# A change to a kernel

A Trainium2 kernel in Tile. Each change is traced through the code before it is run; then its result is given, and at the end why.

## The inputs

From the reference program:

~~~python
D_MODEL = 1024
BATCH = 1
SEQ = 256
DEPTH = 2
N_MEM = 256
N_MIXERS = 2
N_S5 = (DEPTH + 1) // 2
N_RET = DEPTH // 2
S5_GROUP = 16
S5_GROUPS = D_MODEL // S5_GROUP
S5_STATE = 64
DT_MIN = 1e-3
DT_MAX = 1e-1
RET_HEADS = 4
RET_QK_DIM = D_MODEL // RET_HEADS
RET_V_DIM = 2 * RET_QK_DIM
RET_VALUE_WIDTH = RET_HEADS * RET_V_DIM
RET_IN_WIDTH = 2 * D_MODEL + 2 * RET_VALUE_WIDTH
RET_CHUNK = 128
ROPE_BASE = 10000.0
XATTN_HEADS = 4
XATTN_DIM = D_MODEL // XATTN_HEADS
D_FF = 2816
MACARON_WEIGHT = 0.5
EPS = 1e-6
kernel_name = "hybrid_s5_retention_macaron_memxattn"
~~~

The reference program's inputs, by name, type and shape:

~~~text
x: float32 [1, 256, 1024]
mem: float32 [1, 256, 1024]
positions: int32 [1, 256]
norm_gains: float32 [2, 4, 1024]
mem_norm: float32 [1024]
final_norm: float32 [1024]
ffn1_w_in: float32 [2, 1024, 5632]
ffn1_w_out: float32 [2, 2816, 1024]
ffn2_w_in: float32 [2, 1024, 5632]
ffn2_w_out: float32 [2, 2816, 1024]
s5_lam_re: float32 [1, 64, 64]
s5_lam_im: float32 [1, 64, 64]
s5_log_dt: float32 [1, 64]
s5_b_re: float32 [1, 64, 64, 16]
s5_b_im: float32 [1, 64, 64, 16]
s5_c_re: float32 [1, 64, 16, 64]
s5_c_im: float32 [1, 64, 16, 64]
s5_d: float32 [1, 1024]
s5_w_glu: float32 [1, 1024, 2048]
ret_w_in: float32 [1, 1024, 6144]
ret_w_out: float32 [1, 2048, 1024]
xattn_w_q: float32 [2, 1024, 1024]
xattn_w_kv: float32 [2, 1024, 2048]
xattn_w_o: float32 [2, 1024, 1024]
~~~

## The kernel

This version passes the check below. Parts that the changes do not touch are left out, as marked.

~~~python
from contextlib import ExitStack
import numpy as np
import concourse.bass as bass
import concourse.tile as tile
from concourse import mybir
from concourse.masks import make_identity
from concourse._compat import with_exitstack
F32 = mybir.dt.float32
F32R = mybir.dt.float32r
BF16 = mybir.dt.bfloat16
I32 = mybir.dt.int32
AF = mybir.ActivationFunctionType
ALU = mybir.AluOpType
AX = mybir.AxisListType
P = 128
D = 1024
SEQ = 256
DFF = 2816
NB = DFF // 256
KFF = DFF // 128
# ... lines 21 to 30 left out
class Stream:
    def __init__(self, nc, raw_pool, w_pool, plan):
        self.nc, self.raw_pool, self.w_pool, self.plan = nc, raw_pool, w_pool, plan
        self.n_dma = self.n_split = self.n_get = 0
        self.raw, self.parts = {}, {}
        self.raw_open, self.w_open = [], []
        self.index = {c[0]: i for i, c in enumerate(plan)}
        self.t = 0.0
        self.eta, self.last_eta = {}, 0.0
        self.limit = None
        self.held = None
        self.cap = RAW_BUFS
        self.frozen = False
    def pump(self, splits=99, upto=-1):
        while True:
            moved = False
            if self.n_dma < len(self.plan) and len(self.raw_open) < self.cap and not self.frozen:
                key, src, dims, split = self.plan[self.n_dma]
                t = self.raw_pool.tile([P, 1024], F32, tag="raw", name="raw")
# ... lines 50 to 59 left out
                self.raw[self.n_dma] = t
                self.last_eta = max(self.last_eta, self.t) + 1.5
                self.eta[self.n_dma] = self.last_eta + 2.2
                self.raw_open.append(self.n_dma)
                self.n_dma += 1
                moved = True
            if self.n_split < self.n_dma:
# ... lines 67 to 70 left out
                elif len(self.w_open) < W_BUFS and splits > 0 and (i <= upto or self.t >= self.eta[i]) \
                        and (i <= upto or self.limit is None or i < self.index[self.limit]):
                    splits -= 1
                    hi = self.w_pool.tile([P, 1024], F32R, tag="wh", name="wh")
                    lo = self.w_pool.tile([P, 1024], F32R, tag="wl", name="wl")
                    raw = self.raw.pop(i)
                    self.nc.scalar.copy(hi, raw)
                    if self.held is None:
                        self.nc.vector.tensor_sub(lo, raw, hi.bitcast(F32))
                    else:
                        self.held.append((lo, raw, hi))
                    self.raw_open.remove(i)
                    self.parts[i] = (hi, lo)
                    self.w_open.append(i)
# ... lines 85 to 89 left out
        self.held = []
    def release(self, n=99):
        for lo, raw, hi in self.held[:n]:
            self.nc.vector.tensor_sub(lo, raw, hi.bitcast(F32))
        self.held = self.held[n:] if n < 99 else None
    def other(self, us):
        self.last_eta = max(self.last_eta, self.t) + us
    def get(self, key):
        i = self.index[key]
        if self.n_split <= i:
            self.pump(upto=i)
        assert i < (self.n_split if self.plan[i][3] else self.n_dma), (key, self.plan[self.n_split][0])
        return self.parts[i] if self.plan[i][3] else self.raw[i]
    def tick(self):
        self.pump(1)
    def done(self, key):
        i = self.index[key]
        if self.plan[i][3]:
            del self.parts[i]
            self.w_open.remove(i)
        else:
            del self.raw[i]
# ... lines 112 to 118 stand in the diff
    nc = tc.nc
    pe, act, dve, pool = nc.tensor, nc.scalar, nc.vector, nc.gpsimd
    cpool = ctx.enter_context(tc.tile_pool(name="cpool", bufs=1))
    big = ctx.enter_context(tc.tile_pool(name="big", bufs=1))
    raw_pool = ctx.enter_context(tc.tile_pool(name="rawp", bufs=RAW_BUFS))
    w_pool = ctx.enter_context(tc.tile_pool(name="wp", bufs=W_BUFS))
    sm = ctx.enter_context(tc.tile_pool(name="sm", bufs=2))
# ... lines 126 to 128 left out
    def acc(name="acc"):
        return ps_acc.tile([P, 512], F32, tag="acc", name=name)
# ... lines 131 to 137 left out
    def plan_in(key, w, width):
        v = w.rearrange("(k p) (s f) -> p k s f", p=P, s=2)
        for b in range(width // 256):
            for c in range(4):
                plan.append(((key, b, c), v[:, 2 * c:2 * c + 2, :, b * 256:(b + 1) * 256], (2, 2, 256), True))
    def plan_cols(key, w, c0, n, kk):
        v = w.rearrange("(k p) f -> p k f", p=P)
        for c in range(8 // kk):
            plan.append(((key, c), v[:, kk * c:kk * c + kk, c0:c0 + n], (kk, n), True))
    def plan_rows(key, w, order=None):
        for k in order or range(w.shape[0] // P):
            plan.append(((key, k), w[k * P:(k + 1) * P, :], (1024,), True))
# ... lines 150 to 153 left out
    def plan_kv(l, unit):
        w = I["xattn_w_kv"][l]
        if unit < 4:
            plan_cols(("kv", l, unit), w, unit * 256, 256, 4)
        else:
            plan_cols(("kv", l, unit), w, D + (unit - 4) * 512, 512, 2)
    def plan_tab(name, tab, q):
        plan.append(((name, q), tab[q], (1024,), False))
# ... lines 162 to 175 left out
    plan_in("glu", I["s5_w_glu"][0], D)
# ... lines 177 to 180 left out
    for h in range(4):
        plan_cols(("rv", h), rw, 2 * D + h * 512, 512, 2)
    for h in range(4):
        plan_cols(("rq", h), rw, h * 256, 256, 4)
        plan_cols(("rk", h), rw, D + h * 256, 256, 4)
    for h in range(4):
        plan_cols(("rg", h), rw, 4 * D + h * 512, 512, 2)
# ... lines 188 to 196 left out
    x = big.tile([P, 2, D], F32, tag="x", name="x")
    def mm(o, a, b, start, stop):
        ws.t += 0.216 if b.free_size() > 256 else 0.109
        pe.matmul(o, lhsT=a, rhs=b, start=start, stop=stop)
# ... lines 201 to 206 left out
    def run(o, pairs, first=True, last=True):
        n = len(pairs)
        for i, (a, b) in enumerate(pairs):
            mm(o, a, b, first and i == 0, last and i == n - 1)
    bg = []
    def bg_step():
        while bg:
            try:
                next(bg[0])
                return
            except StopIteration:
                bg.pop(0)
    def bg_flush():
        while bg:
            bg_step()
    rstd = {}
    def rsqrt(ms, n, name, more=None):
# ... lines 224 to 226 left out
        if more is None:
# ... lines 228 to 232 left out
    def mean_sq(src, ss):
        junk = sm.tile([P, D], BF16, tag="junk", name="junk", bufs=1)
        act.activation(junk[:, 0:src.shape[-1]], src, AF.Square, scale=1.0 / 32.0, accum_out=ss)
    def ssq(src, parts=1):
        ss = sm.tile([P, 2], F32, tag="ss", name="ss", bufs=4)
        for i in range(parts):
            n = D // parts
# ... lines 240 to 243 left out
    def transposes(src, g, xt, tt, halves=(0, 1)):
        split_all(xt, turned(src, g, tt, halves))
    def turned(src, g, tt, halves=(0, 1)):
        tmps = []
        for half in halves:
# ... lines 249 to 252 left out
            tmp = sm.tile([P, 4, P], F32, tag="t512", name="t512", bufs=2)
            gb = g[:, half * 4:half * 4 + 4].unsqueeze(2).to_broadcast([P, 4, P])
            dve.tensor_tensor(out=tmp, in0=pt, in1=gb, op=ALU.mult)
            tmps.append((tmp, (slice(None), slice(half * 4, half * 4 + 4), slice(tt * P, tt * P + P))))
        return tmps
    def split_all(xt, tmps):
# ... lines 259 to 266 stand in the diff
    class Norm:
        def __init__(self, n):
            self.n = n
            self.xt = None
            self.r = {}
            self.done = set()
        def stat(self, tt):
            self.r[tt] = ssq(x[:, tt, :], 1 + tt)
        def T(self, tt):
            if self.xt is None:
                self.xt = new_xt()
            if tt not in self.done:
                self.done.add(tt)
                transposes(x[:, tt, :], gain(self.n), self.xt, tt)
    def out_proj(keys, lhs, c, nxt, mids=None, tail=TAIL, tmids=None, rest=()):
        banks = [[acc() for _ in range(2)] for _ in range(2)]
        n = len(keys)
        def part(i, tt, halves=(0, 1)):
            wh, wl = ws.get(keys[i])
            a, b = lhs(i, tt)
            for h in halves:
                w = slice(h * 512, h * 512 + 512)
                o = banks[tt][h]
                mm(o, a, wh[:, w], i == 0, False)
                mm(o, a, wl[:, w], False, False)
                mm(o, b, wh[:, w], False, i == n - 1)
        def add(tt, h):
            o = x[:, tt, h * 512:(h + 1) * 512]
            dve.scalar_tensor_tensor(out=o, in0=banks[tt][h], scalar=c, in1=o, op0=ALU.mult, op1=ALU.add)
# ... lines 296 to 315 left out
        nxt.stat(0)
# ... lines 317 to 320 left out
        nxt.T(0)
# ... lines 322 to 329 left out
        nxt.stat(1)
    def glu_blocks(key, nblk, xt, evac, nrm=None, between=None, after=None, order=None, quiet=False, mid=None, banks=None):
        for b in range(nblk):
            for tt in range(2):
                bank = banks[tt] if banks and b == 0 else acc()
                if b == 0 and banks:
                    ws.tick()
                    ws.tick()
                elif b == 0:
                    kts = list(order or range(8))
                    wp = {kt: [w[:, kt % 2 * 512:kt % 2 * 512 + 512] for w in ws.get(key(b, kt // 2))] for kt in kts}
                    st = {kt: [t[:, kt, tt * P:tt * P + P] for t in (xt.hi, xt.lo)] for kt in kts}
                    run(bank, [(st[kt][0], wp[kt][0]) for kt in kts], True, False)
                    run(bank, [(st[kt][0], wp[kt][1]) for kt in kts], False, False)
                    late = [(st[kt][1], wp[kt][0]) for kt in kts]
                else:
                    for c in range(4):
                        wh, wl = ws.get(key(b, c))
                        for k in range(2):
                            kt = 2 * c + k
                            a, lo = (t[:, kt, tt * P:tt * P + P] for t in (xt.hi, xt.lo))
                            w = slice(k * 512, k * 512 + 512)
                            mm(bank, a, wh[:, w], kt == 0, False)
                            mm(bank, a, wl[:, w], False, False)
                            mm(bank, lo, wh[:, w], False, kt == 7)
                        if tt == 1:
                            ws.done(key(b, c))
# ... lines 357 to 362 left out
                if b == 0 and not banks:
                    if tt == 0 and nrm is not None:
                        nrm.T(1)
# ... lines 366 to 368 left out
                    if tt == 1:
                        for c in range(4):
                            ws.done(key(b, c))
# ... lines 372 to 374 left out
                evac(b, tt, bank)
                if after:
                    after(b, tt)
# ... lines 378 to 385 stand in the diff
            s = sm.tile([P, 256], F32, tag="s256", name="s256", bufs=2)
            act.activation(s, bank[:, 0:256], AF.Silu, scale=r)
            h = sm.tile([P, 256], F32, tag="h256", name="h256", bufs=4)
            dve.scalar_tensor_tensor(out=h, in0=bank[:, 256:512], scalar=r, in1=s, op0=ALU.mult, op1=ALU.mult)
            hs[b, tt] = h
        def hT_block(b):
# ... lines 392 to 395 left out
            split(hT.hi[:, 2 * b:2 * b + 2, :], hT.lo[:, 2 * b:2 * b + 2, :], pt)
# ... lines 397 to 400 left out
        glu_blocks(lambda b, c: (("in", l, w), b, c), NB, xt, evac, nrm, between, banks=banks)
# ... lines 402 to 405 left out
            pre_out()
        mids[4] = last_block
        out_proj([(("out", l, w), k) for k in range(KFF)],
# ... lines 409 to 423 stand in the diff
        yield
        pt = ptb()
        tr(pt[:, 0:8], gm, ident[0:8, 0:8])
        dve.tensor_copy(gain(8), pt[:, 0:8])
        out.append(new_mem())
        mem_t = out[0]
        rs = [ssq(raw[:, tt, :]) for tt in range(2)]
        yield
        for tt in range(2):
            act.activation(raw[:, tt, :], raw[:, tt, :], AF.Copy, scale=rs[tt])
        yield
        for tt in range(2):
# ... lines 436 to 460 stand in the diff
            for c in range(4):
                wh, wl = (w.rearrange("p (k f) -> p k f", k=2) for w in ws.get((("kv", l, u), c)))
                for k in range(2):
                    kt = 2 * c + k
                    for m in range(2):
                        t = slice(m * P, m * P + P)
                        mm(banks[m], mem_t.hi[:, kt, t], wh[:, k], kt == 0, False)
                        mm(banks[m], mem_t.hi[:, kt, t], wl[:, k], False, False)
                        mm(banks[m], mem_t.lo[:, kt, t], wh[:, k], False, kt == 7)
                    ws.tick()
                    if kt < 7:
                        yield
                ws.done((("kv", l, u), c))
            f = slice((u - 4) * 512, (u - 4) * 512 + 512)
            for m in range(2):
                split(v_view(kv.hi)[:, m, f], v_view(kv.lo)[:, m, f], banks[m])
        yield
    s5c = {}
    def s5_tables():
# ... lines 480 to 486 stand in the diff
        pool.dma_start(out=ldt, in_=I["s5_log_dt"][0].rearrange("(a b) -> a b", b=2))
        braw = big.tile([P, 2, 32, 16], F32, tag="Yh", name="braw")
        craw = big.tile([P, 2, 8, 2, 64], F32, tag="Yl", name="craw")
        dq = sm.tile([8, 4, 32], F32, tag="dq", name="dq", bufs=1)
        pool.dma_start(out=dq, in_=I["s5_d"][0].rearrange("(j q e) -> q j e", j=4, q=8))
        yield
        e32 = sm.tile([32, 2, 64], F32, tag="t512", name="e32", bufs=2)
        dve.tensor_copy(e32, ldt.unsqueeze(2).to_broadcast([32, 2, 64]))
        pt = ptb()
        tr(pt[:, 0:32], lam[:, 0], ident[0:32, 0:32])
        tr(pt[:, 32:64], lam[:, 1], ident[0:32, 0:32])
        tr(pt[:, 64:96], e32.rearrange("p a b -> p (a b)"), ident[0:32, 0:32])
        dve.tensor_copy(sc[:, 0:3].rearrange("p a b -> p (a b)"), pt[:, 0:96])
        yield
        act.activation(V["dt"], V["ldt"], AF.Exp)
        dve.tensor_mul(V["t0"], V["lr"], V["dt"])
        yield
        act.activation(V["mag"], V["t0"], AF.Exp)
        dve.tensor_mul(V["th"], V["li"], V["dt"])
        yield
# ... lines 507 to 518 left out
        yield
        load(1)
        yield
        load(2)
        yield from reduce_angle(V["th"], V["k"])
        yield
        act.activation(V["s"], V["th"], AF.Sin)
        act.activation(V["c"], V["th"], AF.Sin, scale=0.5)
        yield
        load(3)
        half_cos(V["c"])
        dve.tensor_mul(V["ar"], V["mag"], V["c"])
        dve.tensor_mul(V["ai"], V["mag"], V["s"])
        dve.tensor_scalar_sub(V["nr"], V["ar"], 1.0)
        dve.tensor_mul(V["t0"], V["lr"], V["lr"])
        dve.tensor_mul(V["t1"], V["li"], V["li"])
        dve.tensor_add(V["den"], V["t0"], V["t1"])
        dve.reciprocal(V["den"], V["den"])
        dve.tensor_mul(V["t0"], V["nr"], V["lr"])
        dve.tensor_mul(V["t1"], V["ai"], V["li"])
        dve.tensor_add(V["zr"], V["t0"], V["t1"])
        dve.tensor_mul(V["zr"], V["zr"], V["den"])
        yield
        load(4)
        yield
        load(5)
        dve.tensor_mul(V["t0"], V["ai"], V["lr"])
        dve.tensor_mul(V["t1"], V["nr"], V["li"])
        dve.tensor_sub(V["zi"], V["t0"], V["t1"])
        dve.tensor_mul(V["zi"], V["zi"], V["den"])
        yield
# ... lines 550 to 553 left out
        dve.tensor_copy(pw[:, 0, 1], V["ar"])
        dve.tensor_copy(pw[:, 1, 1], V["ai"])
# ... lines 556 to 559 left out
        for n in (1, 2, 4):
            t = [sm.tile([P, 4, 32], F32, tag="t512", name="tp", bufs=2)[:, 0:n] for _ in range(2)]
            a = [pw[:, c, n:n + 1].to_broadcast([P, n, 32]) for c in range(2)]
            for part in range(2):
                halves(dve, pw[:, :, n + 1:2 * n + 1], a, [pw[:, c, 1:n + 1] for c in range(2)], t, part)
            if n == 2:
                yield
        load(7)
        a8 = cpool.tile([P, 2, 8, 2, 4], F32, tag="a8", name="a8")
        p8 = [pw[:, c, 8].rearrange("p (j q) -> p q j", q=8) for c in range(2)]
        dve.tensor_copy(a8[:, 0, :, 0], p8[0])
        dve.tensor_copy(a8[:, 0, :, 1], p8[0])
        dve.tensor_scalar_mul(a8[:, 1, :, 0], p8[1], -1.0)
# ... lines 573 to 579 stand in the diff
        halves(dve, B, z, [braw[:, 0], braw[:, 1]], t, 0)
        yield
        halves(dve, B, z, [braw[:, 0], braw[:, 1]], t, 1)
        E16 = sm.tile([P, 16], F32, tag="E16", name="E16", bufs=1)
# ... lines 584 to 588 left out
        yield
        for c in range(2):
            act.copy(craw[:, c, :, 1], craw[:, c, :, 0])
        yield
        Cb = big.tile([P, 2, 32, 2, 16], F32, tag="W1", name="Cb")
        pool.memset(Cb.rearrange("p a b c d -> p (a b c d)"), 0.0)
        yield
        for c in range(2):
            for b in range(2):
                pt = acc("tp").rearrange("p (t r) -> p t r", t=4)
                for i in range(4):
                    tr(pt[:, i], craw[:, c, 4 * b + i].rearrange("p m s -> p (m s)"), ident)
                for g in range(2):
                    sl = slice(64 * g, 64 * g + 64)
                    src = pt[sl].rearrange("p t (r g h) -> p (t r) g h", g=2, h=16)[:, :, g]
                    d = CT[sl, c, 16 * b:16 * b + 16]
                    if c == 0:
                        act.copy(d, src)
                    else:
# ... lines 608 to 614 stand in the diff
        s5c["pad"] = pad = [sm.tile([P, 15, 16], F32, tag=f"pad{i}", name="pad", bufs=1) for i in range(2)]
        for i in range(2):
            pool.memset(pad[i], 0.0)
        pwq = pw.rearrange("p c n (j q) -> p c n j q", q=8)
        Bq = B.rearrange("p c (j q) h -> p c j q h", q=8)
        Cq = CT.rearrange("p c (j q) h -> p c j q h", q=8)
        full = [P, 4, 8, 16]
        def vrev(q, part):
            a = [pwq[:, c, 0:8, :, q][:, ::-1].rearrange("p n j -> p j n").unsqueeze(3).to_broadcast(full) for c in range(2)]
            b = [Bq[:, c, :, q].unsqueeze(2).to_broadcast(full) for c in range(2)]
            t = [sm.tile(full, F32, tag="t512", name="tv", bufs=2) for _ in range(2)]
            halves(dve, Vr2[:, q % 2], a, b, t, part)
        def ca(q, part):
            o = sY[:, 1].rearrange("p (c j t h) -> p c j t h", c=2, j=4, t=8)
            a = [pwq[:, c, 1:9, :, q].rearrange("p n j -> p j n").unsqueeze(3).to_broadcast(full) for c in range(2)]
            b = [Cq[:, c, :, q].unsqueeze(2).to_broadcast(full) for c in range(2)]
            t = [sm.tile(full, F32, tag="t512", name="tca", bufs=2) for _ in range(2)]
# ... lines 632 to 634 left out
        def vt(q, b):
            pt = acc("tp").rearrange("p (a e) -> p a e", a=4)
            for i in range(4):
                tr(pt[:, i], Vr2[:, q % 2, i % 2, 2 * b + i // 2].rearrange("p s h -> p (s h)"), ident)
            o = Yl[:, q] if q < 2 else sY[:, 0]
            act.copy(o[:, 512 * b:512 * b + 512], pt.rearrange("p a e -> p (a e)"))
            if b and q >= 2:
                pool.dma_start(out=tabV[q], in_=sY[:, 0])
        def kernels(q):
            Vr, pd = Vr2[:, q % 2], pads[q // 4][:, q % 4]
            pt = acc("tp")
# ... lines 646 to 649 left out
            act.copy(pd, pt[:, 0:P].rearrange("p (s h) -> p s h", h=16))
            dve.scalar_tensor_tensor(out=pd[:, 7], in0=E16, scalar=dT[:, q:q + 1], in1=pd[:, 7], op0=ALU.mult, op1=ALU.add)
        for part in range(2):
            vrev(0, part)
            yield
        for q in range(8):
# ... lines 656 to 658 left out
            yield
# ... lines 660 to 663 left out
            yield
            for part in range(2):
                ca(q, part)
                yield
    def reduce_angle(th, k):
        dve.tensor_scalar(k, th, 1.0 / TWO_PI, MAGIC, op0=ALU.mult, op1=ALU.add)
        dve.tensor_scalar_sub(k, k, MAGIC)
        yield
        for c in (C1, C2, C3):
            dve.scalar_tensor_tensor(out=th, in0=k, scalar=-c, in1=th, op0=ALU.mult, op1=ALU.add)
        yield
        dve.tensor_scalar(th, th, PI, -PI, op0=ALU.min, op1=ALU.max)
    def half_cos(c):
        dve.tensor_mul(c, c, c)
        dve.tensor_scalar(c, c, -2.0, 1.0, op0=ALU.mult, op1=ALU.add)
    class S5In:
# ... lines 680 to 686 stand in the diff
            for q in range(2, 4):
                nc.sync.dma_start(out=self.tabs[q], in_=tabV[q])
# ... lines 689 to 695 stand in the diff
                q = act if (tt, h) == (1, 0) else nc.sync
                q.dma_start(out=xn_d[tt][h].rearrange("j t f -> t j f"), in_=self.xn[:, tt, f].rearrange("t (j f) -> t j f", j=2))
            for h in range(2):
                p = 64 * tt + 32 * h
                nc.sync.dma_start(out=self.xc[p:p + 32], in_=xn_d[tt][h].rearrange("j (c s) f -> (j c) s f", s=8))
# ... lines 701 to 703 left out
        def T(self, tt):
            pass
    def s5(si, kv, fill, nxt):
# ... lines 707 to 712 left out
        def local_table(q):
            if not L2:
                L = big.tile([P, 2, 1024], F32, tag="Yh", name="L2")
                L2.extend([L[:, 0], L[:, 1]])
            pd, L = s5c["pad"][q % 2], L2[q % 2]
            pool.tensor_copy(pd[:, 0:8], s5c["pads"][q // 4][:, q % 4])
            lv = L.rearrange("p (g t h) -> p t g h", g=8, t=8)
            for b in range(2):
                pt = ptb().rearrange("p (t e) -> p t e", t=4)
                for i in range(4):
                    t = 4 * b + i
                    tr(pt[:, i], pd[:, 7 - t:15 - t].rearrange("p s h -> p (s h)"), ident)
                act.copy(lv[:, 4 * b:4 * b + 4], pt.rearrange("p t (g h) -> p t g h", h=16))
# ... lines 726 to 732 stand in the diff
        for b in range(4):
            pt = ptb().rearrange("p (g e) -> p g e", g=4)
            for i in range(4):
# ... lines 736 to 742 stand in the diff
                q = 2 * b + ql
                t = tv[q] if q < 4 else tab("tabV", q)
                vt = t.rearrange("p (j c g s) -> p j c g s", j=4, c=2, g=2)
                for g in range(2):
                    for j in range(4):
                        small(bank[32 * j:32 * j + 32, ql, :, g], U[:, 2 * q + g, 32 * j:32 * j + 32], vt[:, j, :, g], ql == 0 and g == 0, ql == 1 and g == 1, (0, 32 * j))
                if q >= 4:
# ... lines 750 to 756 stand in the diff
            for i in range(4):
                q, c = 2 * b + i // 2, i % 2
                tr(pt[:, P * i:P * i + P], vc[:, q, c].rearrange("p g s -> p (g s)"), ident)
            alt[b % 2](S[:, 1:32, 16 * b:16 * b + 16], pt.rearrange("p (e c) -> p c e", c=32)[:, 0:31])
        a8 = s5c["a8"]
        Sq = S.rearrange("p n (q c j) -> p n q c j", q=8, c=2)
        def scan():
            for n in range(2, 32):
# ... lines 765 to 770 left out
                yield
        sc = scan()
        late = [0.0]
        def adv(us):
            late[0] += us
            while late[0] > 0:
                late[0] -= 1.2
                next(sc, None)
        ws.limit = ("glu", 0, 0)
        ybank = {}
        for qh in range(2):
            for g in range(2):
                ybank[qh, g] = acc("y").rearrange("p (q e) -> p q e", q=4)
            for ql in range(4):
                q = 4 * qh + ql
# ... lines 786 to 794 left out
                for g in range(2):
                    for j in range(4):
                        small(ybank[qh, g][32 * j:32 * j + 32, ql], U[:, 2 * q + g, 32 * j:32 * j + 32],
                              lv[:, j, g], ql == 0, False, (0, 32 * j))
                if q == 1:
                    Y2 = big.tile([P, 2, 1024], F32, tag="Yl", name="ytab")
                    for i, t in enumerate([Y2[:, 0], Y2[:, 1]] + [t[:, 4096:5120].bitcast(F32) for t in (kv.hi, kv.lo)]):
                        nc.sync.dma_start(out=t, in_=tabC[i])
                        tC[i] = t
        Y2 = big.tile([P, 2, 1024], F32, tag="Yh", name="ytab")
# ... lines 805 to 807 left out
        tC[6] = [t[:, 5120:].bitcast(F32) for t in (kv.hi, kv.lo)]
        for c in range(2):
            nc.sync.dma_start(out=tC[6][c], in_=tabC[6][:, 512 * c:512 * c + 512])
        while fill(1.3, keep=3):
# ... lines 812 to 818 stand in the diff
            if not yT:
                yT.extend(big.tile([P, 8, SEQ], F32R, tag=t, name="yT") for t in ("Yh", "Yl"))
            for b in range(2):
                pt = acc("yt").rearrange("p (t e) -> p t e", t=4)
                for i in range(4):
                    tr(pt[:, i], yg[:, 4 * b + i, hf * P:hf * P + P], ident)
                src = pt.rearrange("p t (j c) -> p t j c", j=4)
                o = [t.rearrange("p (j a) (c t) -> p a t j c", a=2, t=8)[:, hf, 4 * b:4 * b + 4] for t in yT]
                split(o[0], o[1], src)
        def carry(q):
            qh, ql = q // 4, q % 4
# ... lines 830 to 833 left out
            for c in range(2):
                for j in range(4):
                    for g in range(2):
                        sl = slice(64 * g, 64 * g + 64)
                        small(ybank[qh, g][32 * j:32 * j + 32, ql], S[sl, :, (q * 2 + c) * 4 + j], ct[c][sl, j], False, ql == 3 and c == 1, (64 * g, 32 * j))
            if q == 7:
                ws.done(("tabC", q))
        def gelu(qh):
            for g in range(2):
                act.activation(ygv[:, g, 4 * qh:4 * qh + 4], ybank[qh, g].rearrange("p q (t h) -> p q t h", h=16),
# ... lines 844 to 861 left out
        yT = XT(*yT)
        def evac(b, tt, bank):
# ... lines 864 to 866 left out
            dve.tensor_tensor(out=h, in0=bank[:, 0:256], in1=s, op=ALU.mult)
            o = x[:, tt, b * 256:b * 256 + 256]
            dve.tensor_add(o, o, h)
            if b == 3:
                nxt.stat(tt)
        def between(b):
            if b == 3:
                nxt.T(0)
                return True
        glu_blocks(lambda b, c: ("glu", b, c), 4, yT, evac, None, between, order=[0, 2, 4, 6, 1, 3, 5, 7], quiet=True)
    def cross_attention(l, nrm, kv, filler, nxt):
        for i, _ in enumerate(filler):
# ... lines 879 to 888 stand in the diff
            def evac(b, tt, bank):
                act.copy(Qf[:, tt], bank)
            glu_blocks(lambda b, c: (("q", l, 0), c), 1, nrm.xt, evac, nrm, mid=lambda: turn_q(0))
            for tt in range(2):
                dve.tensor_scalar_mul(sc[:, tt:tt + 1], nrm.r[tt], 1.0 / 16.0)
        def turn_q(tt):
            pt = ptb().rearrange("p (k t) -> p k t", k=4)
            for k in range(4):
                tr(pt[:, k], Qf[:, tt, k * P:k * P + P], ident)
            for h in range(2):
# ... lines 899 to 918 stand in the diff
            mx = sm.tile([P, 2], F32, tag="xmx", name="xmx", bufs=2)
            nb = sm.tile([P, 2], F32, tag="xnb", name="xnb", bufs=2)
            su = sm.tile([P, 2], F32, tag="xsu", name="xsu", bufs=2)
            dve.tensor_reduce(mx, bank, axis=AX.X, op=ALU.max)
            dve.scalar_tensor_tensor(out=nb, in0=mx, scalar=-1.0, in1=sc, op0=ALU.mult, op1=ALU.mult)
            if mid:
                mid()
            p = sm.tile([P, 2, 256], F32, tag="t512", name="prob", bufs=2)
# ... lines 927 to 933 left out
        def turn(h):
            p = prob.pop(h)
            pt = ptb().rearrange("p (m t) -> p m t", m=2)
            for m in range(2):
                for tt in range(2):
                    tr(pt[:, m, tt * P:tt * P + P], p[:, tt, m * P:m * P + P], ident)
# ... lines 940 to 953 stand in the diff
        warm = sm.tile([P, 1], F32, tag="xw", name="xw", bufs=1)
        act.activation(warm, neghalf[:, 0:1], AF.Exp)
        scores(0)
        q_out(2, b2)
# ... lines 958 to 962 left out
        values(0)
        ws.tick()
        scores(3)
# ... lines 966 to 972 stand in the diff
        W = big.tile([P, 1792], F32, tag="W1", name="rope")
        dm = W[:, 0:1024].rearrange("p (h i) -> p h i", h=4)
        cs = W[:, 1024:1792].rearrange("p (c t) -> p c t", c=3)
        pi = sm.tile([P, SEQ], I32, tag="s256", name="pos", bufs=2)
# ... lines 977 to 980 left out
        rope["dm"], rope["cs"] = dm, cs
        yield
        dve.tensor_copy(cs[:, 2], pi)
        dve.tensor_scalar_mul(cs[:, 2], cs[:, 2], fr)
        k = sm.tile([P, SEQ], F32, tag="t512", name="kk", bufs=2)
        yield from reduce_angle(cs[:, 2], k)
        act.activation(cs[:, 0], cs[:, 2], AF.Sin, scale=0.5)
        act.activation(cs[:, 2], cs[:, 2], AF.Sin)
        yield
        half_cos(cs[:, 0])
        dve.tensor_scalar_mul(cs[:, 1], cs[:, 2], -1.0)
        yield
# ... lines 993 to 1003 stand in the diff
            dve.scalar_tensor_tensor(out=v[1][:, tt, b], in0=bank, scalar=nrm.r[tt], in1=v[0][:, tt, b].bitcast(F32),
                                     op0=ALU.mult, op1=ALU.subtract)
        wide = []
        def after_v(b, tt):
            if (b, tt) == (0, 1):
                for t in range(2):
                    wide.append(sm.tile([P, P], F32, tag="h256", name="rb", bufs=4))
                    dve.tensor_copy(wide[t], nrm.r[t].to_broadcast([P, P]))
        def between_v(b):
            if b == 1:
                pt = ptb().rearrange("p (a t) -> p a t", a=2)
                for t in range(2):
                    tr(pt[:, 0, t * P:t * P + P], wide[t], ident)
                dve.tensor_tensor(out=cs, in0=cs, in1=pt[:, 0].unsqueeze(1).to_broadcast([P, 3, SEQ]), op=ALU.mult)
                return True
# ... lines 1019 to 1042 stand in the diff
            split(pr[0][:, h % 2], pr[1][:, h % 2], s)
        def values(h):
            ph, pl = pr[0][:, h % 2], pr[1][:, h % 2]
            mv = sm.tile([P, 2, 2], F32, tag="bmv", name="bmv", bufs=2)
            banks = []
            for it in range(2):
                bank = acc("rv")
                pairs = []
                for j in range(it + 1):
                    c = slice(it * P, it * P + P) if j == 0 else slice(256, 384)
                    pairs += [(ph[:, c], v[0][:, j, h]), (ph[:, c], v[1][:, j, h]), (pl[:, c], v[0][:, j, h])]
# ... lines 1054 to 1057 left out
                banks.append(bank)
            r = rsqrt(mv[:, :, 1], 2, "grs")
            nb = sm.tile([P, 2], F32, tag="gnb", name="gnb", bufs=2)
            for it in range(2):
                pool.tensor_scalar(out=nb[:, it:it + 1], in0=mv[:, it, 0:1], scalar1=r[:, it:it + 1], scalar2=-1.0,
                                   op0=ALU.mult, op1=ALU.mult)
            def apply():
                for it in range(2):
                    act.activation(o[it][:, h], banks[it], AF.Identity, scale=r[:, it:it + 1], bias=nb[:, it:it + 1])
            return apply
        qk(0)
        qk(1)
        scores(0)
        qk(2)
# ... lines 1072 to 1074 left out
        qk(3)
# ... lines 1076 to 1078 left out
        yT = []
        def evac_g(b, tt, bank):
            s = sm.tile([P, 512], F32, tag="t512", name="sgate", bufs=2)
            act.activation(s, bank, AF.Silu, scale=nrm.r[tt])
# ... lines 1083 to 1089 stand in the diff
                    tr(pt[:, k], o[tt][:, h, k * P:k * P + P], ident)
                sl = (slice(None), slice(4 * h, 4 * h + 4), slice(tt * P, tt * P + P))
                split(yT[0][sl], yT[1][sl], pt)
        def between_g(b):
# ... lines 1094 to 1102 left out
        glu_blocks(lambda b, c: (("rg", b), c), 4, xt, evac_g, None, between_g, after_g)
        if pre_out:
            pre_out()
        out_proj([("ro", k) for k in range(16)],
                 lambda i, tt: (yT[0][:, i, tt * P:tt * P + P], yT[1][:, i, tt * P:tt * P + P]), 1.0, nxt,
                 {1: lambda: turn(3)})
    class Final:
        def __init__(self):
            self.gb = big.tile([P, D], F32, tag="W1", name="fb")
            pool.dma_start(out=self.gb, in_=I["final_norm"].partition_broadcast(P))
        def stat(self, tt):
            y = big.tile([P, D], F32, tag=("Yh", "Yl")[tt], name="fin")
            r = ssq(x[:, tt, :], 1 + tt)
            dve.tensor_mul(y, x[:, tt, :], self.gb)
            for h, q in enumerate((nc.sync, act)):
# ... lines 1118 to 1123 left out
        def T(self, tt):
            pass
    class Later:
        def __init__(self, make):
            self.make, self.obj = make, None
        def get(self):
            if self.obj is None:
# ... lines 1131 to 1136 left out
    with tc.manual_schedule():
        make_identity(nc, ident)
        warm = sm.tile([P, 512], BF16, tag="t512", name="warm", bufs=2)
# ... lines 1140 to 1155 left out
        next(tabs)
        wb = acc("warm")
        def spin(n):
            for i in range(n):
                mm(wb, warm[:, 0:P], warm, True, True)
# ... lines 1161 to 1165 left out
        n0.xt = new_xt()
        n0.done = {0, 1}
        banks = [acc() for _ in range(2)]
        stage = [0, 0]
        first = ("in", 0, 1)
        def part(tt, c, *kinds):
            for kind in kinds:
                a, b = {"hh": (0, 0), "lh": (1, 0), "hl": (0, 1)}[kind]
                w = ws.get((first, 0, c))[b]
                for k in range(2):
                    mm(banks[tt], (n0.xt.hi, n0.xt.lo)[a][:, 2 * c + k, tt * P:tt * P + P], w[:, k * 512:k * 512 + 512],
                       stage[tt] == 0, stage[tt] == 23)
                    stage[tt] += 1
        def high(tmp):
            for t, sl in tmp:
                act.copy(n0.xt.hi[sl], t)
        def low(tmp):
            for t, sl in tmp:
                dve.tensor_sub(n0.xt.lo[sl], t, n0.xt.hi[sl].bitcast(F32))
# ... lines 1185 to 1190 left out
        low(t0)
# ... lines 1192 to 1196 left out
        low(t1)
# ... lines 1198 to 1210 left out
        low(t0)
# ... lines 1212 to 1216 left out
        next(tabs)
        ws.get((first, 1, 1))
        next(tabs)
        n0.stat(0)
        ws.get((first, 1, 2))
        next(tabs)
# ... lines 1223 to 1227 left out
        bg.append(tabs)
        mem_t = []
        def mem_start():
            steps = mem_steps(mem_t)
            next(steps)
            bg.append(steps)
        si = Later(S5In)
        ffn(0, 1, n0, si, mem_start, banks)
        bg_flush()
        kv = new_kv()
# ... lines 1238 to 1262 left out
        kv = new_kv()
# ... lines 1264 to 1287 left out
    I = {n[3:]: nc.dram_tensor(n, a.shape, mybir.dt.from_np(a.dtype), kind="ExternalInput").ap() for n, a in arrays.items()}
# ... lines 1289 to 1293 left out
~~~

## The check

Each version is built for the chip and then run in the instruction-level simulator with its race detector on. The run must end, and the outputs must be finite and agree with the reference within bounds. A version can fail by a data race, a semaphore race, a deadlock, NaN or inf, wrong values, a read of memory that it has not written, or a refusal by the build. The simulator fills memory that was never written with NaN and refuses most reads of bytes that still belong to an earlier tile. Tile gives a tile its slot at its first write; tiles of one tag take their slots in the order in which the code first writes them, while other ready work may be reordered; a deadlock over slots is found when the kernel is built.

## Change 1, to the kernel above

~~~diff
--- before.py
+++ after.py
@@ -112,7 +112,10 @@
             self.raw_open.remove(i)
         self.pump(0)
 class XT:
-    def __init__(self, hi, lo):
+    def __init__(self, hi, lo=None):
+        self.both = None
+        if lo is None:
+            self.both, hi, lo = hi, hi[:, 0], hi[:, 1]
         self.hi, self.lo = hi, lo
 @with_exitstack
 def tile_trunk(ctx: ExitStack, tc: tile.TileContext, I: dict, out: bass.AP):
@@ -259,8 +262,7 @@
         for tmp, sl in tmps:
             split(xt.hi[sl], xt.lo[sl], tmp)
     def new_xt():
-        return XT(big.tile([P, 8, SEQ], F32R, tag="xTh", name="xTh"),
-                  big.tile([P, 8, SEQ], F32R, tag="xTl", name="xTl"))
+        return XT(big.tile([P, 2, 8, SEQ], F32R, tag="xT", name="xT"))
     def split(hi, lo, src, scale=None):
         act.copy(hi, src)
         dve.tensor_sub(lo, src, hi.bitcast(F32))
@@ -378,8 +380,7 @@
                 bg_step()
     def ffn(l, w, nrm, nxt, pre_out=None, banks=None):
         xt = nrm.xt
-        hT = XT(big.tile([P, KFF, SEQ], F32R, tag="A", name="hTh"),
-                big.tile([P, KFF, SEQ], F32R, tag="B", name="hTl"))
+        hT = XT(big.tile([P, 2, KFF, SEQ], F32R, tag="AB", name="hT"))
         hs = {}
         def evac(b, tt, bank):
             r = nrm.r[tt]
@@ -409,15 +410,18 @@
                  lambda i, tt: (hT.hi[:, i, tt * P:tt * P + P], hT.lo[:, i, tt * P:tt * P + P]),
                  0.5, nxt, mids)
     def new_kv():
-        return XT(big.tile([P, 5632], F32R, tag="A", name="kvh"), big.tile([P, 5632], F32R, tag="B", name="kvl"))
+        return XT(big.tile([P, 2, 5632], F32R, tag="AB", name="kv"))
     def k_view(t):
         return t[:, 0:2048].rearrange("p (k m) -> p k m", k=8)
+    def k_both(kv):
+        return kv.both[:, :, 0:2048].rearrange("p c (k m) -> p c k m", k=8)
     def v_view(t):
         return t[:, 2048:4096].rearrange("p (m f) -> p m f", m=2)
     def new_mem():
-        return XT(big.tile([P, 8, SEQ], F32R, tag="Mh", name="memh"), big.tile([P, 8, SEQ], F32R, tag="Ml", name="meml"))
+        return XT(big.tile([P, 2, 8, SEQ], F32R, tag="M", name="mem"))
     def mem_steps(out):
-        raw = big.tile([P, 2, D], F32, tag="xTl", name="mem_raw")
+        s5c["pair"] = pair = big.tile([P, 2, 2048], F32, tag="xT", name="s5pair")
+        raw = pair[:, 1].rearrange("p (t f) -> p t f", t=2)
         nc.sync.dma_start(out=raw, in_=I["mem"][0].rearrange("(t p) f -> p t f", p=P))
         gm = sm.tile([8, P], F32, tag="s256", name="gm", bufs=2)
         nc.sync.dma_start(out=gm, in_=I["mem_norm"].rearrange("(k p) -> k p", p=P))
@@ -436,25 +440,36 @@
             for half in range(2):
                 transposes(raw[:, tt, :], gain(8), mem_t, tt, (half,))
                 yield
-    def by_weights(key, xt, bank, ticks=True):
+    def by_weights(key, xt, ticks=True):
+        banks = [acc("bw").rearrange("p (c t) -> p c t", c=2) for _ in range(2)]
         for c in range(2):
             wh, wl = (w.rearrange("p (k f) -> p k f", k=4) for w in ws.get((key, c)))
             for k in range(4):
                 kt = 4 * c + k
                 for m in range(2):
                     f = slice(m * P, m * P + P)
-                    mm(bank[:, m], wh[:, k, f], xt.hi[:, kt], kt == 0 and m == 0, False)
-                    mm(bank[:, m], wh[:, k, f], xt.lo[:, kt], False, False)
-                    mm(bank[:, m], wl[:, k, f], xt.hi[:, kt], False, kt == 7 and m == 1)
+                    mm(banks[m], wh[:, k, f], xt.both[:, :, kt], kt == 0, False)
+                    mm(banks[m][:, 0], wl[:, k, f], xt.hi[:, kt], False, kt == 7)
                 if k % 2 and (ticks is True or c < ticks):
                     ws.tick()
                 if kt < 7:
                     yield
             ws.done((key, c))
+        low = sm.tile([P, 2, SEQ], F32, tag="t512", name="bws", bufs=2)
+        for m in range(2):
+            act.copy(low[:, m], banks[m][:, 1])
+        for m in range(2):
+            dve.tensor_add(low[:, m], low[:, m], banks[m][:, 0])
+        return low
+    def last(steps):
+        while True:
+            try:
+                next(steps)
+            except StopIteration as e:
+                return e.value
     def kv_unit(l, u, mem_t, kv):
         if u < 4:
-            bank = acc("kv").rearrange("p (m t) -> p m t", m=2)
-            yield from by_weights(("kv", l, u), mem_t, bank)
+            bank = yield from by_weights(("kv", l, u), mem_t)
             split(k_view(kv.hi)[:, 2 * u:2 * u + 2], k_view(kv.lo)[:, 2 * u:2 * u + 2], bank)
         else:
             banks = [acc("kv") for _ in range(2)]
@@ -480,7 +495,8 @@
         sc = sm.tile([P, 17, 32], F32, tag="sc", name="sc", bufs=1)
         names = "lr li ldt dt mag th k s c ar ai nr den zr zi t0 t1".split()
         V = {n: sc[:, i] for i, n in enumerate(names)}
-        lam = big.tile([32, 2, P], F32, tag="Mh", name="lam")
+        M = big.tile([P, 2, 2048], F32, tag="M", name="s5tab")
+        lam = M[0:32, 0, 0:256].rearrange("p (a b) -> p a b", a=2)
         ldt = sm.tile([32, 2], F32, tag="ldt", name="ldt", bufs=1)
         pool.dma_start(out=lam[:, 0], in_=I["s5_lam_re"][0].rearrange("(a b) p -> a (b p)", b=2))
         pool.dma_start(out=lam[:, 1], in_=I["s5_lam_im"][0].rearrange("(a b) p -> a (b p)", b=2))
@@ -573,7 +589,7 @@
         dve.tensor_copy(a8[:, 1, :, 1], p8[1])
         s5c["a8"] = a8
         yield
-        BC = big.tile([P, 2, 2, 32, 16], F32, tag="Ml", name="bc")
+        BC = M[:, 1].rearrange("p (a c r h) -> p a c r h", a=2, c=2, r=32)
         B, CT = BC[:, 0], BC[:, 1]
         t = [sm.tile([P, 32, 16], F32, tag="t512", name="tb", bufs=2) for _ in range(2)]
         z = [V[n].unsqueeze(2).to_broadcast([P, 32, 16]) for n in ("zr", "zi")]
@@ -608,7 +624,7 @@
                         act.mul(d, src, -1.0)
                     pool.tensor_copy(Cb[sl, c, 16 * b:16 * b + 16, g], d)
                 yield
-        Vr2 = big.tile([P, 2, 2, 4, 8, 16], F32, tag="Mh", name="Vr2")
+        Vr2 = M[:, 0].rearrange("p (a c j s h) -> p a c j s h", a=2, c=2, j=4, s=8)
         sY = big.tile([P, 2, 1024], F32, tag="Yh", name="sY")
         s5c["V"] = Yl = big.tile([P, 2, 1024], F32, tag="Yl", name="tabV01")
         s5c["pads"] = pads = [sm.tile([P, 4, 8, 16], F32, tag=t, name="pads", bufs=1) for t in ("sc", "pads")]
@@ -680,7 +696,7 @@
         def __init__(self):
             self.gb = big.tile([P, D], F32, tag="W1", name="gb")
             pool.dma_start(out=self.gb, in_=I["norm_gains"][0, 1].partition_broadcast(P))
-            self.xn = big.tile([P, 2, D], F32, tag="xTh", name="xn")
+            self.xn = s5c["pair"][:, 0].rearrange("p (t f) -> p t f", t=2)
             self.xc = None
             Y = big.tile([P, 2, 1024], F32, tag="Yh", name="ytab")
             self.tabs = {q: (Y if q // 2 else s5c["V"])[:, q % 2] for q in range(4)}
@@ -689,7 +705,7 @@
         def stat(self, tt):
             r = ssq(x[:, tt, :], 1 + tt)
             if self.xc is None:
-                self.xc = big.tile([P, 8, 256], F32, tag="xTl", name="xc")
+                self.xc = s5c["pair"][:, 1].rearrange("p (s f) -> p s f", s=8)
             for h in range(2):
                 f = slice(512 * h, 512 * h + 512)
                 dve.scalar_tensor_tensor(out=self.xn[:, tt, f], in0=x[:, tt, f], scalar=r, in1=self.gb[:, f], op0=ALU.mult, op1=ALU.mult)
@@ -726,7 +742,8 @@
         ws.limit = (("kv", 0, 2), 1)
         fill(11.8)
         alt = [act.copy, dve.tensor_copy]
-        xg = big.tile([P, 16, 8, 16], F32, tag="xTh", name="xg")
+        pair = s5c["pair"]
+        xg = pair[:, 0].rearrange("p (g s h) -> p g s h", g=16, s=8)
         for b in range(4):
             alt[b % 2](xg[:, 4 * b:4 * b + 4], si.xc[:, :, 64 * b:64 * b + 64].rearrange("p s (g h) -> p g s h", h=16))
         ws.limit = None
@@ -736,7 +753,7 @@
                 tr(pt[:, i], xg[:, 4 * b + i].rearrange("p s h -> p (s h)"), ident.rearrange("p (t j c) -> p j t c", t=2, j=4))
             alt[b % 2](U[:, 4 * b:4 * b + 4], pt)
         fill(1.0)
-        vc = big.tile([P, 8, 2, 2, 64], F32, tag="xTh", name="vc")
+        vc = pair[:, 0].rearrange("p (q c g s) -> p q c g s", q=8, c=2, g=2)
         for b in range(4):
             bank = acc("v").rearrange("p (q c g s) -> p q c g s", q=2, c=2, g=2)
             for ql in range(2):
@@ -750,7 +767,7 @@
                     ws.done(("tabV", q))
             alt[b % 2](vc[:, 2 * b:2 * b + 2].rearrange("p q c g s -> p (q c g s)"), bank.rearrange("p q c g s -> p (q c g s)"))
         fill(1.0)
-        S = big.tile([P, 32, 64], F32, tag="xTl", name="S")
+        S = pair[:, 1].rearrange("p (n e) -> p n e", n=32)
         dve.memset(S[:, 0], 0.0)
         for b in range(4):
             pt = ptb()
@@ -812,7 +829,7 @@
             adv(1.3)
         for _ in sc:
             pass
-        yg = big.tile([P, 8, 256], F32, tag="xTh", name="yg")
+        yg = pair[:, 0].rearrange("p (t e) -> p t e", t=8)
         ygv = yg.rearrange("p t (q g h) -> p g q t h", g=2, h=16)
         yT = []
         def y_out(hf):
@@ -879,10 +896,10 @@
             if i == 3:
                 nrm.T(1)
         Q = big.tile([P, 2, 2, 512], F32R, tag="W1", name="xq")
-        PT = big.tile([P, 2, 2, 512], F32R, tag="Mh", name="xp")
-        Qf = big.tile([P, 2, 512], F32, tag="Ml", name="xqf")
-        oT = XT(big.tile([P, 8, SEQ], F32R, tag="Yh", name="oTh"), big.tile([P, 8, SEQ], F32R, tag="Yl", name="oTl"))
-        K, V = [k_view(kv.hi), k_view(kv.lo)], [v_view(kv.hi), v_view(kv.lo)]
+        PT = big.tile([P, 2, 2, 512], F32R, tag="M", name="xp")
+        Qf = big.tile([P, 2, 512], F32, tag="Yh", name="xqf")
+        oTs = []
+        K, V = k_both(kv), [v_view(kv.hi), v_view(kv.lo)]
         sc = sm.tile([P, 2], F32, tag="xsc", name="xsc", bufs=1)
         prob = {}
         def first_q():
@@ -899,20 +916,21 @@
                 hi, lo = (Q[:, h, i].rearrange("p (m t) -> p m t", m=2)[:, :, tt * P:tt * P + P] for i in range(2))
                 split(hi, lo, pt[:, 2 * h:2 * h + 2])
         def q_of(h, mid=None):
-            bank = acc("q")
-            for i, _ in enumerate(by_weights(("q", l, h), nrm.xt, bank.rearrange("p (m t) -> p m t", m=2), 1 if h < 3 else 0)):
+            steps = by_weights(("q", l, h), nrm.xt, 1 if h < 3 else 0)
+            for i in range(7):
+                next(steps)
                 if i == 3 and mid:
                     mid()
-            return bank
+            return last(steps)
         def q_out(h, bank):
-            split(Q[:, h % 2, 0], Q[:, h % 2, 1], bank)
+            split(Q[:, h % 2, 0], Q[:, h % 2, 1], bank.rearrange("p m t -> p (m t)"))
         def scores(h, mid=None):
             bank = acc("s").rearrange("p (t m) -> p t m", t=2)
             qh, ql = (Q[:, h % 2, i].rearrange("p (m t) -> p m t", m=2) for i in range(2))
             for tt in range(2):
                 t = slice(tt * P, tt * P + P)
                 for m in range(2):
-                    kh, kl = K[0][:, 2 * h + m], K[1][:, 2 * h + m]
+                    kh, kl = (K[:, i, 2 * h + m] for i in range(2))
                     mm(bank[:, tt], qh[:, m, t], kh, tt == 0 and m == 0, False)
                     mm(bank[:, tt], qh[:, m, t], kl, False, False)
                     mm(bank[:, tt], ql[:, m, t], kh, False, tt == 1 and m == 1)
@@ -940,14 +958,17 @@
             pt = pt.rearrange("p m t -> p (m t)")
             split(PT[:, h % 2, 0], PT[:, h % 2, 1], pt)
         def values(h):
+            if not oTs:
+                oTs.append(XT(*(big.tile([P, 8, SEQ], F32R, tag=t, name="oT") for t in ("Yh", "Yl"))))
+            oT = oTs[0]
             bank = acc("o").rearrange("p (d t) -> p d t", d=2)
-            ph, pl = (PT[:, h % 2, i].rearrange("p (m t) -> p m t", m=2) for i in range(2))
+            pb = PT[:, h % 2].rearrange("p i (m t) -> p i m t", m=2)
             for d in range(2):
                 f = slice(h * 256 + d * P, h * 256 + d * P + P)
                 for m in range(2):
-                    mm(bank[:, d], V[0][:, m, f], ph[:, m], d == 0 and m == 0, False)
-                    mm(bank[:, d], V[0][:, m, f], pl[:, m], False, False)
-                    mm(bank[:, d], V[1][:, m, f], ph[:, m], False, d == 1 and m == 1)
+                    mm(bank[:, d], V[0][:, m, f], pb[:, 0, m], d == 0 and m == 0, False)
+                    mm(bank[:, d], V[0][:, m, f], pb[:, 1, m], False, False)
+                    mm(bank[:, d], V[1][:, m, f], pb[:, 0, m], False, d == 1 and m == 1)
             split(oT.hi[:, 2 * h:2 * h + 2], oT.lo[:, 2 * h:2 * h + 2], bank)
         first_q()
         b2 = q_of(2, lambda: turn_q(1))
@@ -966,7 +987,7 @@
         values(1)
         ws.tick()
         out_proj([(("wo", l), k) for k in range(8)],
-                 lambda i, tt: (oT.hi[:, i, tt * P:tt * P + P], oT.lo[:, i, tt * P:tt * P + P]), 1.0, nxt,
+                 lambda i, tt: tuple(t[:, i, tt * P:tt * P + P] for t in (oTs[0].hi, oTs[0].lo)), 1.0, nxt,
                  {0: lambda: turn(2), 1: lambda: turn(3), 2: lambda: values(2)}, 5, {3: lambda: values(3)}, ((1, 1), (2, 1)))
     rope = {}
     def rope_steps():
@@ -993,11 +1014,11 @@
     def retention(nrm, nxt, pre_out=None):
         dm, cs = rope["dm"], rope["cs"]
         xt = nrm.xt
-        Ah = big.tile([P, 5632], F32R, tag="A", name="vh")
-        Al = big.tile([P, 5632], F32R, tag="B", name="vl")
+        AB = big.tile([P, 2, 5632], F32R, tag="AB", name="rv")
+        Ah, Al = AB[:, 0], AB[:, 1]
         v = [t[:, 0:4096].rearrange("p (j h f) -> p j h f", j=2, h=4) for t in (Ah, Al)]
         pr = [t[:, 4096:4864].rearrange("p (b i) -> p b i", b=2) for t in (Ah, Al)]
-        QK = [big.tile([P, 2, 2, 512], F32R, tag=t, name="rqk") for t in ("Mh", "Ml")]
+        QK = big.tile([P, 2, 2, 2, 512], F32R, tag="M", name="rqk")
         o = [big.tile([P, 4, 512], F32, tag=t, name="ro") for t in ("Yh", "Yl")]
         def evac_v(b, tt, bank):
             act.activation(v[0][:, tt, b], bank, AF.Copy, scale=nrm.r[tt])
@@ -1019,24 +1040,22 @@
         glu_blocks(lambda b, c: (("rv", b), c), 4, xt, evac_v, nrm, between_v, after_v)
         def qk(h):
             for i, n in enumerate(("rq", "rk")):
-                bank = acc("qk").rearrange("p (m t) -> p m t", m=2)
-                for _ in by_weights((n, h), xt, bank):
-                    pass
-                a, b = [sm.tile([P, 2, SEQ], F32, tag="t512", name="rot", bufs=2) for _ in range(2)]
-                dve.tensor_tensor(out=a, in0=bank, in1=cs[:, 0].unsqueeze(1).to_broadcast([P, 2, SEQ]), op=ALU.mult)
-                dve.tensor_tensor(out=b, in0=bank[:, ::-1], in1=cs[:, 1:3], op=ALU.mult)
+                a = last(by_weights((n, h), xt))
+                b = sm.tile([P, 2, SEQ], F32, tag="t512", name="rot", bufs=2)
+                dve.tensor_tensor(out=b, in0=a[:, ::-1], in1=cs[:, 1:3], op=ALU.mult)
+                dve.tensor_tensor(out=a, in0=a, in1=cs[:, 0].unsqueeze(1).to_broadcast([P, 2, SEQ]), op=ALU.mult)
                 dve.tensor_add(a, a, b)
-                d = [t[:, h % 2, i].rearrange("p (m t) -> p m t", m=2) for t in QK]
+                d = [QK[:, i, h % 2, c].rearrange("p (m t) -> p m t", m=2) for c in range(2)]
                 split(d[0], d[1], a)
         def scores(h):
             bank = acc("rs").rearrange("p (j i) -> p j i", j=2)
-            qh, ql, kh, kl = (QK[x_][:, h % 2, i].rearrange("p (m t) -> p m t", m=2) for i in range(2) for x_ in range(2))
+            q, k = (QK[:, i, h % 2].rearrange("p c (m t) -> p c m t", m=2) for i in range(2))
             for j in range(2):
                 t = slice(j * P, j * P + P)
                 for m in range(2):
-                    mm(bank[:, j], kh[:, m, t], qh[:, m], j == 0 and m == 0, False)
-                    mm(bank[:, j], kh[:, m, t], ql[:, m], False, False)
-                    mm(bank[:, j], kl[:, m, t], qh[:, m], False, j == 1 and m == 1)
+                    mm(bank[:, j], k[:, 0, m, t], q[:, 0, m], j == 0 and m == 0, False)
+                    mm(bank[:, j], k[:, 0, m, t], q[:, 1, m], False, False)
+                    mm(bank[:, j], k[:, 1, m, t], q[:, 0, m], False, j == 1 and m == 1)
             s = sm.tile([P, 384], F32, tag="t512", name="rp", bufs=2)
             dve.tensor_mul(s[:, 0:256], bank[:, 0], dm[:, h])
             dve.tensor_mul(s[:, 256:384], bank[:, 1, P:], dm[:, h, 0:P])
@@ -1083,7 +1102,8 @@
             dve.tensor_mul(o[tt][:, b], o[tt][:, b], s)
         def turn(h):
             if not yT:
-                yT.extend(big.tile([P, 16, SEQ], F32R, tag=t, name="ryT") for t in "AB")
+                t = big.tile([P, 2, 16, SEQ], F32R, tag="AB", name="ryT")
+                yT.extend((t[:, 0], t[:, 1]))
             for tt in range(2):
                 pt = ptb().rearrange("p (k t) -> p k t", k=4)
                 for k in range(4):
~~~

### Trace

1. Hunks in order.
- `XT` accepts one combined tile, keeping it as `both`, with `hi, lo = hi[:, 0], hi[:, 1]`.
- `new_xt`: tags xTh/xTl become xT. `hT` and `new_kv`: A/B become AB. `new_mem`: Mh/Ml become M. `k_both` is added.
- `mem_steps`: `raw` becomes `pair[:, 1]` of a tile in xT.
- `by_weights`: two banks per unit, one 512-wide matmul per weight block, and a sum `low` in SBUF tag t512. `last` returns a generator's value.
- S5 tables: `lam`, `BC` and `Vr2` become views of one M tile.
- `S5In` and `s5`: `xn`, `xc`, `xg`, `vc`, `S` and `yg` become views of `pair`.
- Cross attention: `PT` in M, `Qf` moved to Yh, `oT` made lazily, `K` a four-dim view, `q_of` rewritten.
- Retention: `AB`, a five-dim `QK`, `qk` working from SBUF. `ryT` in AB.

2. Sizes. xT: 2·8·256 = 4096 words, equal to the old 2048 + 2048; `pair` is 2·2048. AB: 2·22·256 = 2·5632, and `ryT` is 2·4096. M: 4096 for `mem`, 4096 for `QK` (2·2·2·512), 2048 for `PT`. Views: `BC` 2·2·32·16 = 2048, `Vr2` 2·2·4·8·16 = 2048, `lam` 2·128 = 256 words on 32 partitions, `vc` 8·2·2·64 = 2048, `S` 32·64 = 2048, `xg` 16·8·16 = 2048. Every rearrange divides, and nothing grows.

3. `by_weights` arithmetic. `mm(banks[m], wh[:, k, f], xt.both[:, :, kt], kt == 0, False)` has a moving operand of [128, 2, 256], 512 columns and one full bank. Column half 0 receives wh·hi, half 1 wh·lo. Then `mm(banks[m][:, 0], wl..., xt.hi[:, kt], False, kt == 7)` adds wl·hi to half 0. At kt 0 the starting matmul writes the whole bank, so both halves are overwritten; kt 1 to 7 accumulate. Each m owns a bank, so one start cannot clear the other's bits, the hazard the Trainium skill's PSUM page describes. Is half 1 closed? Its last matmul has stop False. That page states that the last flag has no effect on hardware and that a synchronised partial read is allowed. The replaced code likewise gave only the m == 1 half a stop.

4. Evacuation. `act.copy(low[:, m], banks[m][:, 1])` followed by `dve.tensor_add(low[:, m], low[:, m], banks[m][:, 0])`. Each vector instruction has one PSUM input, which is legal. The add reads `low`, which the copy wrote, so the two accesses to one bank are ordered by that data. The result is wh·hi + wl·hi + wh·lo, the old three terms.

5. Who has `both`? `by_weights` receives `mem_t` (from `new_mem`), `nrm.xt` and retention's `xt` (from `new_xt`), all one-tile. The two-argument users, `XT(*yT)` in `s5` and `oTs`, reach only `.hi` and `.lo`.

6. Generators. By hand, `by_weights` yields for kt 0 to 6, seven times. `q_of` does seven `next`, with `mid` after the fourth, then `last(steps)` runs kt 7 and returns `low`. In `kv_unit`, `yield from` returns `low` and `split` follows with no yield between, so a background unit cannot leave `low` pending.

7. t512 has two slots; can `low` exhaust them? In `qk`, `a` and `b` make two, both consumed by `tensor_add` and `split` before the next call. `b` reads `a[:, ::-1]` before `a` is overwritten in place, so the rotation is the old one. In attention, `b2` spans `scores(0)`: `b2` plus `prob[0]` is two, then `q_out(2, b2)` frees one. For head 3 the calls are in left-out lines 958 to 962. `q_of`'s `mid` runs before `low` is written and `scores`' `mid` runs before `p`, so a `turn(0)` in either place would release a slot in time. Those lines are unseen and the verdict cannot rest on them.

8. xT lifetime. `mem_start` is `pre_out`, called after `glu_blocks` has read all of the feed-forward `xt`, so the DMA into `pair[:, 1]` waits only on earlier-written reads. `S5In` is built lazily for `out_proj`, after `next(steps)` has set `s5c["pair"]`. Is `xc` written while `raw` is still needed? The old `raw` and `xc` shared xTl, so slot order already demanded `raw`'s reads first. The new views share one tile and program order decides; `stat` is in `out_proj`, and the background steps between are partly left out.

9. Inside `s5`. `xg` overwrites `xn` after the DMAs out of it and reads `si.xc` in the other half. `U`'s transposes read `xg` before `vc` is written. `S` starts at `dve.memset(S[:, 0], 0.0)`, after `xc`'s last read in the `xg` copies; `S[:, 1:32]` is filled from `pt`. `yg` comes after the scan and after `vc` was transposed. All are overlapping ranges of one tracked tile. `nxt.T(0)` at b == 3 opens the next xT tile after `y_out` and `carry`.

10. M lifetime. The tables tile is used only in `s5_tables`; `bg` runs `tabs` to its end before `mem_steps`, so `new_mem`'s first write follows. Within it, `Vr2` overwrites `lam` long after the transposes of `lam`, and `BC` has its own half. `PT` is first written in `turn(0)`, after the filler has finished the kv units that read `mem_t`.

11. Yh. `Qf` is written in `first_q`, following the s5 `yT` or retention `o`, both finished in their `glu_blocks` or `out_proj`. `oT` first takes Yh in `values(0)`, and `turn_q(1)`, the last read of `Qf`, ran inside `q_of(2)` before it. The laziness thus prevents a cycle: `split(oT.hi...)` follows the last `Qf` read. The `out_proj` lambda looks up `oTs[0]` only after `values(0)`.

12. PSUM count. A K unit now holds two acc banks across yields. V units already did, with `banks = [acc("kv") for _ in range(2)]`, among the same foreground. The pool's bank count is left out, but nothing printed shows a higher peak.

13. Index check in retention. `QK[:, i, h % 2, c]` stores query at i = 0, key at 1, high at c = 0, low at 1; `scores` reads `k[:, 0]`, `q[:, 0]`, `q[:, 1]`, `k[:, 1]`, the same three products. `K[:, i, 2 * h + m]` and `pb[:, i, m]` match likewise.

14. Weighing. No printed line fails. The riskiest new access is `low` in t512 held as `b2` across `scores(0)`; `q_out(2, b2)` closes it with two slots in use. The residual risk is a slot deadlock in the unseen head-3 lines. The forecast is a pass.

Verdict before the run: it passes the check (chance of passing: 80 in 100).

### Result

The version passed the check. It also gave the right result on a Trainium2 chip.

## Why change 1 passed

A near version deadlocked:

~~~text
DeadlockException: Deadlock detected!
Tile raw_7663 (needed by I-7664, InstDMACopy from kernel.py::59) is waiting for a slot of tag 'raw' (without tag= or offset=, a tile's tag is its name) of pool 'rawp' (bufs=5); all of that tag's slots are held by raw_7557, raw_7569, raw_7581, raw_7605, raw_7627.
Tile rot_7643 (needed by I-7645, InstTensorTensor from kernel.py::1046) is waiting for a slot of tag 't512' of pool 'sm' (bufs=2); all of that tag's slots are held by bws_7637, rot_7642.
If the tiles on a line above must be live at the same time, raise bufs= for their tag or give some of them another tag.
  line 1310, in kernel: with tile.TileContext(nc) as tc:
~~~

From that version to this one:

~~~diff
--- before.py
+++ after.py
@@ -1041,8 +1041,8 @@
         def qk(h):
             for i, n in enumerate(("rq", "rk")):
-                bank = last(by_weights((n, h), xt))
-                a, b = [sm.tile([P, 2, SEQ], F32, tag="t512", name="rot", bufs=2) for _ in range(2)]
-                dve.tensor_tensor(out=a, in0=bank, in1=cs[:, 0].unsqueeze(1).to_broadcast([P, 2, SEQ]), op=ALU.mult)
-                dve.tensor_tensor(out=b, in0=bank[:, ::-1], in1=cs[:, 1:3], op=ALU.mult)
+                a = last(by_weights((n, h), xt))
+                b = sm.tile([P, 2, SEQ], F32, tag="t512", name="rot", bufs=2)
+                dve.tensor_tensor(out=b, in0=a[:, ::-1], in1=cs[:, 1:3], op=ALU.mult)
+                dve.tensor_tensor(out=a, in0=a, in1=cs[:, 0].unsqueeze(1).to_broadcast([P, 2, SEQ]), op=ALU.mult)
                 dve.tensor_add(a, a, b)
                 d = [QK[:, i, h % 2, c].rearrange("p (m t) -> p m t", m=2) for c in range(2)]
~~~

The place most likely to break is `qk` in retention. `by_weights` used to leave its result in a PSUM bank. It now returns `low`, a tile of tag `t512` with `bufs=2`, and the rotation needs scratch from that same tag.

The near version kept the returned tile as `bank` and then made two more, `a` and `b`: three live tiles for two slots. Its message names them: `bws_7637` and `rot_7642` hold the slots and `rot_7643` waits. `rot_7643` is `b`, whose first write reads `bank[:, ::-1]`. So `bws_7637` cannot be released until that instruction runs, and `rot_7642` waits for the later `tensor_add`. The `raw` line is likely a consequence of the stopped schedule.

This version takes the returned tile itself as `a` and makes only `b`, which gives two tiles. The line that makes this safe is `dve.tensor_tensor(out=b, in0=a[:, ::-1], ...)`, placed before `a` is multiplied in place, so `b` reads the unrotated halves. `split` then ends `a` before the next call.

In the kernel before the change, `bank` lay in PSUM, so `a` and `b` fitted in the two slots. The rule, that live tiles of one tag may not exceed its `bufs`, comes from the message. The near version gives no program, so nothing of it reaches a chip.

The trace in hindsight. The forecast was right. Step 7 decided it: it counted `a` and `b` as the only two `t512` tiles in `qk` and saw that `b` reads `a[:, ::-1]` before the in-place write. Step 14 ranked `b2` across `scores(0)` as riskiest instead; the near run shows that `qk`, which also fills both slots, left no room for a third tile.

Step 11 is false in one clause: it says that making `oT` lazily prevents a cycle. Tile gives a tile its slot at its first write, so an `oT` made at the start would also take `Yh` only in `values(0)`, after the last read of `Qf`. That order of writes and reads, which the step also names, is what keeps it safe. Step 12 is thin: it counts the second bank only for a K unit, though `q_of` and `qk` also went from one bank to two.

Steps 7 (head 3), 8, 9, 10 and 12 rested in part on left-out lines. The pass settles the head-3 slots, the PSUM bank count and the order of the shared views for the build and simulator; the chip run gave the right result.

To carry over. When a helper's result moves from PSUM into a tile of a shared SBUF tag, count at each caller the tiles of that tag live together against `bufs`. If the result is then reused in place, check that every other read of its old value comes first.
